# A change to a kernel

A Trainium2 kernel in raw Bass. Each change is traced through the code before it is run; then its result is given, and at the end why.

## The inputs

From the reference program:

~~~python
D_MODEL = 1024
BATCH = 1
SEQ = 512
DEPTH = 2
HEAD_DIM = 64
GROUP_HEADS = 4
GROUP_WIDTH = GROUP_HEADS * HEAD_DIM
N_GROUPS = 4
MIX_WIDTH = N_GROUPS * GROUP_WIDTH
BLOCK = 128
NEG_INF = -1e30
FOX_H = GROUP_HEADS
FOX_BIAS_INIT = 3.0
MLA_H = GROUP_HEADS
MLA_Q_RANK = D_MODEL // 4
MLA_KV_RANK = D_MODEL // 8
MLA_NOPE = HEAD_DIM
MLA_ROPE = HEAD_DIM // 2
MLA_V = HEAD_DIM
ROPE_THETA = 10000.0
SB_H = GROUP_HEADS
SWA_H = GROUP_HEADS
SWA_KV_H = 2
WINDOW = 128
D_FF = ((8 * D_MODEL + 767) // 768) * 256
ALPHA = (2.0 * DEPTH) ** 0.25
BETA = (8.0 * DEPTH) ** -0.25
SPLIT_SIZES = (
    FOX_H * HEAD_DIM, FOX_H * HEAD_DIM, FOX_H * HEAD_DIM, FOX_H,
    MLA_Q_RANK, MLA_KV_RANK, MLA_ROPE,
    SB_H * HEAD_DIM, SB_H * HEAD_DIM, SB_H * HEAD_DIM,
    SWA_H * HEAD_DIM, SWA_KV_H * HEAD_DIM, SWA_KV_H * HEAD_DIM,
)
IN_WIDTH = sum(SPLIT_SIZES)
MIX_WIDTH_2 = D_MODEL
DA_WIDTH = MIX_WIDTH_2 // 2
SC_WIDTH = MIX_WIDTH_2 // 4
DA_HEAD_DIM = 64
Q_BLOCK = 128
def setup_inputs(seed=0):
    out = dict(first_inputs(seed))
    for name, value in second_inputs(seed + 1).items():
        if name != "x":
            out[name + "_2"] = value
    return out
def setup_inputs(seed=0):
    import zlib
    import numpy as np
    out = dict(_drawn_inputs(seed))
    spreads = {}
    factors = {'fox_b_f': 26.392,
     'mla_g_q': 8.0,
     'mla_g_kv': 4.183,
     'swa_sinks': 3.68,
     'mix_g': 2.832,
     'ffn1_norm_2': 4.28,
     'lam_k1_2': 5.857,
     'lam_k2_2': 8.0,
     'subln_gain_2': 20.45,
     'lru_conv_b_2': 13.626,
     'lru_ba_2': 170.939,
     'lru_bx_2': 64.0,
     'ffn2_norm_2': 6.345,
     'final_norm_2': 21.102,
     'mix_norm_2': 3.077,
     'lru_wa_2': 3.109}
    for name, (base, spread) in spreads.items():
        noise = np.random.default_rng([zlib.crc32(name.encode()), seed]).standard_normal(out[name].shape)
        drawn = base * np.exp(spread * noise) if base else spread * noise
        out[name] = __import__('jax').numpy.asarray(drawn.astype(out[name].dtype))
    for name, factor in factors.items():
        out[name] = (out[name] * factor).astype(out[name].dtype)
    return out
~~~

## The kernel

This version passes the check below. Parts that the changes do not touch are left out, as marked.

~~~python
from contextlib import ExitStack, contextmanager
import math
import numpy as np
import concourse.bass as bass
from concourse import mybir
F32 = mybir.dt.float32
F32R = mybir.dt.float32r
ALU = mybir.AluOpType
ACT = mybir.ActivationFunctionType
AX = mybir.AxisListType
P = 128
D = 1024
S = 512
DEPTH = 2
HD = 64
DC = D // P
TT = S // P
FF = 2816
FC = FF // P
# ... lines 20 to 23 left out
SLOTS = 4
UNIT = 8 * P
# ... lines 26 to 33 left out
C2 = dict(ffn1=0, mix=8, ffn2=16, sc_w=24, lru_w=30, lru_b=38, ba=40, bx=42, lam=44, subln=46,
          final=47, lq1=55, lk1=56, lq2=57, lk2=58)
# ... lines 36 to 40 left out
LN_HALVED = dict(ln1=DC - 2, ln2=DC - 1)
LN_SOURCE = dict(ln1=("wo",), ln2=("ffn", "down"))
def ln_parts(tag):
    first = LN_HALVED[tag]
# ... lines 45 to 52 left out
GROUP_ITEMS = 2 * TT
# ... lines 54 to 59 stand in the diff
    item = item_at(n)
# ... lines 61 to 63 left out
def turned_at(i):
    return i * (i + 1) // 2
def group_at(n, behind):
    g, at = divmod(n - GROUP_ITEMS - behind, GROUP_ITEMS)
# ... lines 68 to 71 left out
        lo, hi = max(m * T5W, bank * S), min((m + 1) * T5W, (bank + 1) * S)
# ... lines 73 to 101 left out
        for key in mine:
# ... lines 103 to 106 left out
    def done(self, key, n=1):
        assert key not in self.events, (self.name, key)
        self.total += n
        self.events[key] = [self.total, {}]
        self.open[-1].append(key)
        self.counts.found[self.name] = self.events
        return self.sem, n
    def number(self, key, rounds=None):
# ... lines 115 to 117 left out
        value, loops = known[self.name][key]
# ... lines 119 to 122 left out
    def after(self, key, rounds=None):
        return self.sem, self.number(key, rounds)
# ... lines 125 to 130 left out
        (start, _), (later, loops) = known[self.name][first], known[self.name][again]
        name, _, i = self.counts.loops[-1]
# ... lines 133 to 135 left out
    def slot(self, key, depth):
        if not self.counts.known:
            return 0
        value, loops = self.counts.known[self.name][key]
        assert all(each % depth == 0 for each, _ in loops.values()), (self.name, key, loops)
        return (value - self.credit - 1) % depth
def build(nc, t, known):
    counts = Counts(known)
    loop = counts.loop
    with ExitStack() as ctx:
        def sb(name, shape, dt=F32):
            return ctx.enter_context(nc.sbuf_tensor(name, shape, dt))
        def overlay(*entries):
            with ExitStack() as scope:
                return [scope.enter_context(nc.sbuf_tensor(*entry)) for entry in entries]
        counts.signals = []
        def signal(name, credit=0):
            s = Signal(counts, ctx.enter_context(nc.semaphore(name)), name, credit)
            counts.signals.append(s)
            return s
        resid = sb("resid", [P, DC, S])
# ... lines 157 to 159 left out
        ident = sb("ident", [P, P])
# ... lines 161 to 163 left out
        ones = sb("ones", [P, P])
        zero = sb("zero", [P, 2])
        par1 = sb("par1", [P, N1])
        par2 = sb("par2", [P, N2 + 2])
        small = sb("small", [P, 128])
        cum = sb("cum", [4, S])
        sb("to_line", [P, 8])
        scale_by, diag = overlay(("scale_by", [P, S], F32), ("diag", [P, 4 * TT, P], F32))
        aug_k, aug_q = overlay(("aug_k", [P, S], F32R), ("aug_q", [P, 4, S], F32R))
        ln_shift, ln_sum, ln_squares, ln_square = overlay(
# ... lines 174 to 183 stand in the diff
         lat_hi, lat_lo) = overlay(
# ... lines 185 to 189 left out
        _, probs, probs_t = overlay(("kept_through_attention", [P, 30, S], F32), ("probs", [P, 8, S], F32),
# ... lines 191 to 205 stand in the diff
            ("bucket_r", [P, T5W], F32R), ("t5_row", [P, 8, T5W], F32))
# ... lines 207 to 209 left out
        bank_s = [ctx.enter_context(nc.psum_tensor(f"bank_s{i}", [P, S], F32)) for i in range(4)]
        stat_bank = bank_s[3]
# ... lines 212 to 216 left out
        rel_in = signal("rel_in")
# ... lines 218 to 223 stand in the diff
        hi_split = signal("hi_split")
        w_split = signal("w_split", SLOTS)
        w_used = signal("w_used", SLOTS)
        sums = signal("sums")
        scores_ready = signal("scores_ready")
        turned = signal("turned")
        a_read = signal("a_read", 2)
        s_read = signal("s_read", 4)
        x_hi = signal("x_hi")
        squared = signal("squared")
        rooted = signal("rooted")
# ... lines 235 to 237 left out
        v_read = signal("v_read", 2)
        x_lo = signal("x_lo")
        value = signal("value")
        centered = signal("centered")
        scaled = signal("scaled")
        diag_ready = signal("diag_ready")
# ... lines 244 to 247 left out
        dve_step = signal("dve_step")
# ... lines 249 to 271 left out
                    pool.wait_ge(w_used.sem, w_split.before(("unit", u))[1])
                    pool.tensor_tensor(zero[:, 1:2], zero[:, 0:1], zero[:, 0:1], ALU.add)
                    pool.tensor_copy(w_hi[:, u, :], raw[:, u, :]).then_inc(*hi_split.done(("unit", u)))
# ... lines 275 to 278 left out
        def _(pe):
            def a_bank(key):
                pe.wait_ge(*a_read.before(key))
                return bank_a[a_read.slot(key, 2)]
            def v_bank(key):
                pe.wait_ge(*v_read.before(key))
                return bank_v[v_read.slot(key, 2)]
# ... lines 286 to 288 left out
            def unit(key):
                pe.wait_ge(w_split.sem, w_used.number(key))
                return w_used.slot(key, SLOTS)
            def mm3(out, lhs_hi, lhs_lo, rhs_hi, rhs_lo, first, last):
                pe.matmul(out, lhs_hi, rhs_hi, start=first, stop=False)
                pe.matmul(out, lhs_hi, rhs_lo, start=False, stop=False)
                return pe.matmul(out, lhs_lo, rhs_hi, start=False, stop=last)
            def w_tile(u, k, n=P):
                return w_hi[:, u, k * n:(k + 1) * n], w_lo[:, u, k * n:(k + 1) * n]
# ... lines 298 to 305 left out
            def is_split(tag):
                return lambda c: x_lo.after((tag, c))
# ... lines 308 to 321 left out
            def token_sums(key, source, n=0, bank=stat_bank):
                for tile in range(TT):
                    mm = pe.matmul(bank[:, n + tile:n + tile + 1], source[:, tile * P:(tile + 1) * P],
                                   ones[:, 0:1], start=True, stop=True, skip_group_check=True)
                mm.then_inc(*sums.done(key))
            def spread(tag, groups=1, diagonal=diag):
                for g in range(groups):
                    pe.wait_ge(*diag_ready.after((tag, g)))
                    pe.matmul(bank_s[g][:, :], ones[:, :], diagonal[:, g * TT:(g + 1) * TT, :], start=True, stop=True
                              ).then_inc(*sums.done((tag, "spread", g)))
# ... lines 332 to 334 left out
            def early_sums(tag, ready, source):
                pe.wait_ge(*ready)
                token_sums((tag, "sum"), source, 0, a_bank(tag))
# ... lines 338 to 425 left out
            def turn(key, source, n):
                pe.wait_ge(*probs_ready.after(key))
                b = a_bank(key)
# ... lines 429 to 453 stand in the diff
                values_of = dict(fox=lambda j, h: fox_v[:, j, half(h)], mla=lambda j, h: mla_v[:, j, half(h)],
                                 stick=lambda j, h: sw_v[:, j, half(h)],
                                 swa=lambda j, h: sw_v[:, j, 256 + h // 2 * HD:256 + (h // 2 + 1) * HD])[tag]
                for h in PAIRS[tag][p]:
                    pe.wait_ge(*a_read.after((tag, h, TT - 1)))
# ... lines 459 to 546 left out
            def attention():
                scores = dict(fox=fox_scores, mla=mla_scores, stick=stick_scores, swa=swa_scores)
                for n in range(len(STREAM) + TURN_LAG + 1):
# ... lines 550 to 558 left out
                    if item_at(m):
                        tag, p, i = item_at(m)
                        for k, h in enumerate(PAIRS[tag][p]):
# ... lines 562 to 571 stand in the diff
                    n, cut = (i + 1) * P, slice(i * P, (i + 1) * P)
                    lo = max(i - 1, 0) * P
                    banks = s_banks([("diff", h, i, m) for m in range(2)])
                    for m, b in enumerate(banks):
                        pe.matmul(b[:, 0:n], mix2[half(m), h, cut], da_k[half(m), h, 0:n], start=True, stop=True)
                    for m, b in enumerate(banks):
                        pe.matmul(b[:, lo:n], ident_r[:, :], t5_hi[:, 2 * h + m, 256 - (n - lo):256],
                                  start=False, stop=True, skip_group_check=True)
# ... lines 580 to 589 stand in the diff
            pe.wait_ge(*dve_step.after("rel_lo"))
# ... lines 591 to 644 left out
            with loop(pe, "layer2", DEPTH):
# ... lines 646 to 653 left out
                for n in range(2):
# ... lines 655 to 690 stand in the diff
        @block.scalar
        def _(act):
            def a_bank(key):
                return bank_a[a_read.slot(key, 2)]
            def split_hi(tag, c, source, dest=xn_hi):
                act.activation(dest[:, c, :], source, ACT.Copy).then_inc(*x_hi.done((tag, c)))
            def split_hi_half(tag, c, s, source):
                act.activation(xn_hi[:, c, HALVES[s]], source, ACT.Copy).then_inc(*x_hi.done((tag, c, s)))
            def square(key, source, out):
                act.activation(out, source, ACT.Square).then_inc(*squared.done(key))
            def root(tag, groups):
                act.wait_ge(*dve_step.after((tag, "var")))
                act.activation(small[:, 16:16 + groups * TT], small[:, 0:groups * TT], ACT.Sqrt
                               ).then_inc(*rooted.done(tag))
            def copy_bank(key, ready, out, rows=slice(0, P), n=S, func=ACT.Copy, **kw):
                act.wait_ge(*ready.after(key))
                act.activation(out, a_bank(key)[rows, 0:n], func, **kw).then_inc(*a_read.done(key))
            def apply_norm(tag, groups, per, dest):
                for c in range(groups * per):
                    last = c % per == per - 1
                    act.wait_ge(*(scaled if last else value).after((tag, c)))
                    split_hi(tag, c, work[:, c % 4, :], dest)
# ... lines 713 to 716 left out
            def keep_sums(key, g):
                act.wait_ge(*sums.after((key, "sum")))
                act.activation(small[:, g * TT:(g + 1) * TT], a_bank(key)[:, 0:TT], ACT.Copy).then_inc(*a_read.done(key))
# ... lines 720 to 785 left out
            def exp_item(key, slot, n, item):
                act.wait_ge(*row_max.after(key))
# ... lines 788 to 802 stand in the diff
                tag, p, i = item_at(m)
                lo, n = first_block(tag, i), i + 1 - first_block(tag, i)
# ... lines 805 to 918 left out
            act.wait_ge(*par2_in.after("first"))
            act.wait_ge(*x_lo.after(("ln2", DC - 1, 1)))
            gained("first", C2["ffn1"], lambda c: None)
            with loop(act, "layer2", DEPTH) as l:
# ... lines 923 to 929 stand in the diff
                    copy_bank(("lg", n), w_used, lru_g[:, n, :])
                for n in range(2):
                    copy_bank(("scc", n), w_used, sc_c[:, n, :])
# ... lines 933 to 940 stand in the diff
                act.activation(small[:, 96:98], lam, ACT.Abs).then_inc(*act_step.done("lam_abs"))
                act.wait_ge(*act_step.after("lam_abs"))
# ... lines 943 to 950 stand in the diff
                                  bias=par2[:, C2[column] + c:C2[column] + c + 1])
                act.wait_ge(*a_read.after(("gate", "i", 1)))
                act.wait_ge(*dve_step.after("s8"))
                for c in range(2):
                    act.activation(lru_a[:, c, :], gate_r[:, c, :], ACT.Exp, scale=small[:, 104 + c:105 + c]
                                   ).then_inc(*act_step.done(("lru_a", c)))
                    act.activation(gate_r[:, c, :], gate_r[:, c, :], ACT.Tanh, scale=small[:, 102 + c:103 + c]
                                   ).then_inc(*act_step.done(("tanh", c)))
                for c in range(2):
                    act.wait_ge(*dve_step.after(("mult2", c)))
                    act.activation(gate_r[:, c, :], gate_r[:, c, :], ACT.Sqrt).then_inc(*act_step.done(("mult", c)))
# ... lines 962 to 988 stand in the diff
                ffn_scaled("ffn2", "rms3")
                act.wait_ge(*par2_in.after("next"))
                gained("next", C2["ffn1"], lambda c: act.wait_ge(*v_read.after(("ffn2", "down", c))))
            root("final", 1)
        @block.vector
        def _(dve):
            def v_bank(key):
                return bank_v[v_read.slot(key, 2)]
            def step(ins, key):
                ins.then_inc(*dve_step.done(key))
                dve.wait_ge(*dve_step.after(key))
            def split_lo(tag, c, source, hi=xn_hi, lo=xn_lo):
                dve.wait_ge(*x_hi.after((tag, c)))
                dve.tensor_tensor(lo[:, c, :], source, hi[:, c, :].bitcast(F32), ALU.subtract
                                  ).then_inc(*x_lo.done((tag, c)))
# ... lines 1004 to 1014 left out
            def inverse_root(tag, groups, n, eps, source=stat_bank):
                dve.tensor_scalar(small[:, 0:groups * TT], source[:, 0:groups * TT], 1.0 / n, eps,
                                  ALU.mult, ALU.add).then_inc(*dve_step.done((tag, "var")))
                inverse(tag, groups)
# ... lines 1019 to 1058 left out
            def times_factor(out, signalled, ready, source=None):
                dve.wait_ge(*ready)
                dve.tensor_tensor(out, out if source is None else source, scale_by[:, :], ALU.mult).then_inc(*signalled)
# ... lines 1062 to 1123 left out
                dve.tensor_tensor(work[:, 3, :], resid[:, 0, :], resid[:, 1, :], ALU.add).then_inc(*added.done((tag, "first")))
# ... lines 1125 to 1363 left out
            with loop(dve, "layer2", DEPTH):
# ... lines 1365 to 1376 left out
                for c in range(2):
# ... lines 1378 to 1380 left out
                    for d in (1, 2, 3):
                        ins = dve.scalar_tensor_tensor(out=xr[:, c, d:S], in0=lru_x[:, c, 0:S - d], scalar=w(3 - d),
                                                       in1=xr[:, c, d:S], op0=ALU.mult, op1=ALU.add)
                        step(ins, ("lconv", c, d) if d < 3 else ("xr", c))
                for n in range(2):
                    key = ("scx", n)
                    times_factor(sc_c[:, n, :], dve_step.done(("scc", n)), a_read.after(("scc", n)))
                    times_factor(sc_x[:, n, :], v_read.done(key), w_used.after(key), v_bank(key)[:, :])
# ... lines 1389 to 1404 stand in the diff
                dve.wait_ge(*act_step.after("lam_exp"))
# ... lines 1406 to 1420 left out
                dve.tensor_scalar(small[:, 126:127], small[:, 68:69], par2[:, N2:N2 + 1], None, ALU.subtract
# ... lines 1422 to 1432 stand in the diff
                    step(dve.tensor_scalar(lru_x[:, c, :], gate_r[:, c, :], 1.0, None, ALU.add), ("t1", c))
# ... lines 1434 to 1439 stand in the diff
                    step(dve.tensor_tensor(xr[:, c, :], xr[:, c, :], gate_r[:, c, :], ALU.mult), ("b", c))
# ... lines 1441 to 1443 left out
                    dve.tensor_tensor(mix2[:, 6 + c, :], lru_x[:, c, :], lru_g[:, c, :], ALU.mult
                                      ).then_inc(*dve_step.done(("mix2", 6 + c)))
                for tile in (1, 3):
# ... lines 1447 to 1453 stand in the diff
                            key, k = ("diff", h, i, m), 32 + 2 * (n % 8) + m
# ... lines 1455 to 1457 left out
                    if 1 <= n <= len(heads):
                        h, i = heads[n - 1]
                        w, k, slot = (i + 1) * P, 2 * ((n - 1) % 8), (n - 1) % 4 * 2
                        dve.wait_ge(*s_read.after(("diff", h, i, 1)))
# ... lines 1462 to 1465 left out
                                               None, ALU.mult), ("p0", h, i))
# ... lines 1467 to 1485 stand in the diff
                dve.wait_ge(*par2_in.after("next"))
                down("ffn2", lambda c: gained_lo("next", C2["ffn1"], c))
            factor("final")
            for c in range(DC):
                dve.scalar_tensor_tensor(out=resid[:, c, :], in0=resid[:, c, :], scalar=col(par2, C2, "final", c),
                                         in1=scale_by[:, :], op0=ALU.mult, op1=ALU.mult).then_inc(*scaled.done(("final", c)))
# ... lines 1492 to 1494 left out
def _proj_units(w):
    return [_cols_unit(w[:, c:c + P]) for c in range(0, w.shape[1], P)]
def _row_units(w):
    per = UNIT // w.shape[1]
    return [w[n * per * P:(n + 1) * per * P].reshape(per, P, -1).transpose(1, 0, 2).reshape(P, UNIT)
            for n in range(DC // per)]
# ... lines 1501 to 1508 left out
def _units(a):
# ... lines 1510 to 1516 left out
        first = np.zeros((D, P), np.float32)
# ... lines 1518 to 1536 left out
        out += _proj_units(wo) + _ffn_units(a["w_gate"][l], a["w_up"][l], a["w_down"][l])
# ... lines 1538 to 1546 stand in the diff
    return np.stack(out).reshape(UNITS // SLOTS, SLOTS, P, UNIT)
def _parameters(a):
    pairs = [0, 2, 1, 3]
    par1 = np.zeros((DEPTH, P, N1), np.float32)
    par2 = np.zeros((DEPTH + 1, P, N2 + 2), np.float32)
    lru_w = np.zeros((DEPTH, P, 4, P), np.float32)
# ... lines 1553 to 1582 left out
    par2[DEPTH] = par2[DEPTH - 1]
    return par1, par2, lru_w
def _tables():
    at = np.arange(P)
# ... lines 1587 to 1605 left out
    return dict(ident=np.eye(P, dtype=f32), mask=causal, strict=strict,
                bucket_of=bucket_of, rope=np.ascontiguousarray(rope), alibi=np.ascontiguousarray(alibi))
def arrays(inputs):
    a = {k: np.asarray(v) for k, v in inputs.items()}
    par1, par2, lru_w = _parameters(a)
# ... lines 1611 to 1613 left out
def program(nc, ins):
    t = {name: nc.dram_tensor(f"in_{name}", a.shape, F32, kind="ExternalInput").ap() for name, a in ins.items()}
    t["out"] = nc.dram_tensor("out_0", (P, DC, S), F32, kind="ExternalOutput").ap()
    rows = nc.dram_tensor("t5_rows", (8, P, T5W), F32, kind="Internal")
# ... lines 1618 to 1623 left out
    ins = arrays(inputs)
# ... lines 1625 to 1633 left out
~~~

## The check

Each version is built for the chip and then run in the instruction-level simulator with its race detector on. The run must end, and the outputs must be finite and agree with the reference within bounds. A version can fail by a data race, a semaphore race, a deadlock, NaN or inf, wrong values, a read of memory that it has not written, or a refusal by the build. The simulator fills memory that was never written with NaN and refuses most reads of bytes that still belong to an earlier tile.

## Change 1, to the kernel above

~~~diff
--- before.py
+++ after.py
@@ -54,6 +54,22 @@
 FILLERS = (("sq", 0), ("sq", 1), ("sk", 0), ("sk", 1), ("sv", 0), ("sv", 1), ("sv", 2), ("sv", 3),
            ("wq", 0), ("wq", 1), "wk")
 OUT_CHUNK = dict(fox=0, mla=2, stick=4, swa=6)
+DIFF_ITEMS = [(h, i) for h in range(4) for i in range(TT)]
+DIFF_LAG = 2
+DIFF_FILLERS = ((("k2", 1), 0, 2), (("q2", 2), 2, 4), (("k2", 2), 4, 6), (("q2", 3), 6, 8), (("k2", 3), 8, 10),
+                (("scb", 0), 10, 13), (("scb", 1), 13, 16))
+OPEN_ENDS = 3
+EARLY_CHUNKS = ((6, 7), (4, 5))
+def diff_filler_chunks(n):
+    for key, begin, end in DIFF_FILLERS:
+        if begin <= n < end:
+            at = [DC * k // (end - begin) for k in range(end - begin + 1)]
+            return key, range(at[n - begin], at[n - begin + 1])
+    return None, ()
+def diff_filler_ended(n):
+    return next((key for key, _, end in DIFF_FILLERS if end == n), None)
+def head_ending_at(n):
+    return DIFF_ITEMS[n][0] if 0 <= n < len(DIFF_ITEMS) and DIFF_ITEMS[n][1] == TT - 1 else None
 def item_at(n):
     return STREAM[n] if 0 <= n < len(STREAM) else None
 def pair_ending_at(n):
@@ -174,10 +190,10 @@
             ("ln_shift", [P, S], F32), ("ln_sum", [P, S], F32), ("ln_squares", [P, S], F32),
             ("ln_square", [P, 2, S], F32))
         tails, = overlay(("tails", [P, 4, S], F32))
+        _, t5_lo = overlay(("factor_kept", [P, S], F32), ("t5_lo", [P, 8, 256], F32R))
         sb("place_of_factors", [P, 5 * S])
         work = sb("work", [P, 4, S])
         xn_hi, xn_lo = overlay(("xn_hi", [P, DC, S], F32R), ("xn_lo", [P, DC, S], F32R))
-        probs2_t, probs2 = overlay(("probs2_t", [P, 2, TT, S], F32), ("probs2", [P, 8, S], F32))
         sb("place_of_xn", [P, 2 * DC * S])
         h_hi, h_lo = overlay(("h_hi", [P, FC, S], F32R), ("h_lo", [P, FC, S], F32R))
         (qmix, fox_k, fox_v, sb_k, sw_v, swa_k, mla_q, mla_k, mla_v, alibi, cq, rope,
@@ -191,15 +207,19 @@
                                     ("probs_t", [P, 2, turned_at(TT), P], F32))
         lat_diag = qmix[:, 4:6, :].rearrange("p c (t k) -> p (c t) k", k=P)
         group_squares = fox_k
-        (mix2, da_k, da_v, sc_c, sc_x, sc_b, lru_x, lru_g, xr, gate_r, gate_i, lru_a, lru_w, t5_hi, t5_lo) = overlay(
-            ("mix2", [P, DC, S], F32), ("da_k", [P, 4, S], F32), ("da_v", [P, TT, S], F32),
-            ("sc_c", [P, 2, S], F32), ("sc_x", [P, 2, S], F32), ("sc_b", [P, 2, S], F32),
-            ("lru_x", [P, 2, S], F32), ("lru_g", [P, 2, S], F32), ("xr", [P, 2, S], F32),
-            ("gate_r", [P, 2, S], F32), ("gate_i", [P, 2, S], F32), ("lru_a", [P, 2, S], F32),
-            ("lru_w", [P, 4, P], F32), ("t5_hi", [P, 8, 256], F32R),
-            ("t5_lo", [P, 8, 256], F32R))
-        _, mix_hi, mix_lo = overlay(("mix2_again", [P, DC, S], F32), ("mix_hi", [P, DC, S], F32R),
-                                    ("mix_lo", [P, DC, S], F32R))
+        mix2, mix_hi, mix_lo_place, probs2, probs2_t, t5_hi, gate_i = overlay(
+            ("mix2", [P, DC, S], F32), ("mix_hi", [P, DC, S], F32R), ("mix_lo", [P, DC, S], F32R),
+            ("probs2", [P, 8, S], F32), ("probs2_t", [P, 2, turned_at(TT), P], F32), ("t5_hi", [P, 8, 256], F32R),
+            ("gate_i", [P, 2, S], F32))
+        _, da_k, _, da_v, _, sc_c, sc_x, lru_x, lru_g, xr, gate_r, _, _, mix_lo_heads = overlay(
+            ("mix2_again", [P, DC, S], F32), ("da_k", [P, 4, S], F32), ("mix_hi_late", [P, 4, S], F32),
+            ("da_v", [P, TT, S], F32), ("mix_lo_late", [P, 4, S], F32), ("sc_c", [P, 2, S], F32),
+            ("sc_x", [P, 2, S], F32), ("lru_x", [P, 2, S], F32), ("lru_g", [P, 2, S], F32), ("xr", [P, 2, S], F32),
+            ("gate_r", [P, 2, S], F32), ("gap", [P, S], F32), ("t5_hi_again", [P, 8, 256], F32),
+            ("mix_lo_heads", [P, 3, S], F32R))
+        lru_a, lru_w = work[:, 0:2, :], work[:, 2, :].rearrange("p (m k) -> p m k", k=P)
+        def mix_lo_of(c):
+            return mix_lo_heads[:, c, :] if c < 3 else mix_lo_place[:, c, :]
         bucket_of, rel, rel_far, rel_rows, rel_hi, rel_lo, bucket_r, t5_row = overlay(
             ("bucket_of", [P, T5W], F32), ("rel", [P, 8], F32), ("rel_far", [P, 8], F32),
             ("rel_rows", [P, 8, P], F32), ("rel_hi", [P, 8, P], F32R), ("rel_lo", [P, 8, P], F32R),
@@ -218,6 +238,7 @@
         x_in = [signal(f"x_in{c}") for c in range(DC)]
         par_in = signal("par_in")
         par2_in = signal("par2_in")
+        lru_in = signal("lru_in")
         t5_out = signal("t5_out")
         out_done = signal("out_done")
         fills = signal("fills")
@@ -429,25 +450,7 @@
                 for j in range(n):
                     mm = pe.transpose(b[:, j * P:(j + 1) * P], source[:, j * P:(j + 1) * P], ident[:, :])
                 mm.then_inc(*turned.done(key))
-            def attend(items, scores, turn_item, finish, extra=None):
-                lag = 3
-                for n in range(len(items) + lag + 1):
-                    if n < len(items):
-                        scores(items[n])
-                    if lag <= n < len(items) + lag:
-                        turn_item(n - lag)
-                    if n > lag and items[n - lag - 1][1] == TT - 1:
-                        finish(items[n - lag - 1][0])
-                    if extra:
-                        extra(n)
-            heads = [(h, i) for h in range(4) for i in range(TT)]
-            def values(tag, h, v, pt):
-                pe.wait_ge(*a_read.after((tag, h, TT - 1)))
-                b = v_bank((tag, "out", h))
-                for j in range(TT):
-                    mm = pe.matmul(b[:, j * P:S], v(j, h), pt[:, h % 2, j, j * P:S],
-                                   start=(j == 0), stop=True, skip_group_check=True)
-                mm.then_inc(*sums.done((tag, "out", h)))
+            heads = DIFF_ITEMS
             def half(n):
                 return slice(n * HD, (n + 1) * HD)
             def pair_values(tag, p):
@@ -562,10 +565,6 @@
                             turn((tag, h, i), probs[:, (2 * m + k) % 8, :], i + 1 - first_block(tag, i))
                     if group_at(n, 5):
                         early_sums(group_at(n, 5), added.after((group_at(n, 5), "squares")), group_squares[:, 0, :])
-            def head_sums(n):
-                h = n // 4 - 2
-                if n % 4 == 1 and h in (0, 1):
-                    early_sums(("subln", h), squared.after(("subln", h)), work[:, h, :])
             def diff():
                 def scores(item):
                     h, i = item
@@ -580,10 +579,84 @@
                         pe.matmul(b[:, lo:n], ident_r[:, :], t5_lo[:, 2 * h + m, 256 - (n - lo):256],
                                   start=False, stop=True, skip_group_check=True
                                   ).then_inc(*scores_ready.done(("diff", h, i, m)))
-                attend(heads, scores,
-                       lambda n: turn(("diff", *heads[n]), probs2[:, n % 4 * 2, :], heads[n][1] + 1),
-                       lambda h: values("diff", h, lambda j, h: da_v[:, j, h * P:(h + 1) * P], probs2_t),
-                       lambda n: head_sums(n))
+                def head_values(h):
+                    pe.wait_ge(*a_read.after(("diff", h, TT - 1)))
+                    b = v_bank(("diff", "out", h))
+                    for i in range(TT):
+                        for j in range(i + 1):
+                            mm = pe.matmul(b[:, i * P:(i + 1) * P], da_v[:, j, h * P:(h + 1) * P],
+                                           probs2_t[:, h % 2, turned_at(i) + j, :], start=(j == 0), stop=(j == i),
+                                           skip_group_check=True)
+                    mm.then_inc(*sums.done(("diff", "out", h)))
+                def filler(n):
+                    key, chunks = diff_filler_chunks(n)
+                    if key is None:
+                        return
+                    if 0 in chunks:
+                        filler_bank[key] = v_bank(key)
+                    u = unit(key) if 0 in chunks else w_used.slot(key, SLOTS)
+                    for c in chunks:
+                        mm = mm3(filler_bank[key][:, :], *w_tile(u, c), xn_hi[:, c, :], xn_lo[:, c, :], c == 0, c == DC - 1)
+                    if DC - 1 in chunks:
+                        mm.then_inc(*w_used.done(key))
+                banks = {}
+                def end_chunks(c, ks):
+                    u = w_used.slot(("wout", c), SLOTS)
+                    for k in ks:
+                        if c == 0:
+                            pe.wait_ge(*x_lo.after(("subln", k)))
+                        mm = mm3(banks[c][:, :], *w_tile(u, k), mix_hi[:, k, :], mix_lo_of(k), k == EARLY_CHUNKS[0][0], k == 3)
+                    return mm
+                def open_end(c):
+                    unit(("wout", c))
+                    banks[c] = stat_bank if c == 2 else v_bank(("wout", c))
+                def head_row(h):
+                    pe.wait_ge(*diag_ready.after(("headrow", h)))
+                    if h == 3:
+                        pe.wait_ge(*value.after(("subln", 0)))
+                    pe.matmul(bank_s[h % 3][:, :], ones[:, :], diag[:, h * TT:(h + 1) * TT, :], start=True, stop=True
+                              ).then_inc(*sums.done(("headrow", h)))
+                ready = {0: a_read.after(("v2", 2)), 1: v_read.after(("k2", 1)), 2: v_read.after(("k2", 2)),
+                         3: v_read.after(("k2", 3))}
+                for n in range(len(heads) + DIFF_LAG + 1):
+                    if n < len(heads):
+                        h, i = heads[n]
+                        if i == 0:
+                            pe.wait_ge(*ready[h])
+                        scores(heads[n])
+                    if head_ending_at(n - DIFF_LAG - 1) is not None:
+                        head_values(head_ending_at(n - DIFF_LAG - 1))
+                    filler(n)
+                    if DIFF_LAG <= n < len(heads) + DIFF_LAG:
+                        m = n - DIFF_LAG
+                        turn(("diff", *heads[m]), probs2[:, m % 4 * 2, :], heads[m][1] + 1)
+                    h = n // 4 - 2
+                    if n % 4 == 0 and h >= 0:
+                        early_sums(("subln", h), squared.after(("subln", h)), work[:, h, :])
+                    if n == len(heads):
+                        open_end(0)
+                    if n in (len(heads), len(heads) + 1):
+                        end_chunks(0, EARLY_CHUNKS[n - len(heads)])
+                for h in range(3):
+                    if h == 0:
+                        pe.wait_ge(*s_read.after(("diff", 3, TT - 1, 1)))
+                    head_row(h)
+                open_end(1)
+                end_chunks(1, EARLY_CHUNKS[0] + EARLY_CHUNKS[1])
+                early_sums(("subln", 3), squared.after(("subln", 3)), work[:, 3, :])
+                end_chunks(0, range(3))
+                end_chunks(1, range(3))
+                head_row(3)
+                open_end(2)
+                end_chunks(2, EARLY_CHUNKS[0] + EARLY_CHUNKS[1] + (0, 1, 2))
+                for c in range(OPEN_ENDS):
+                    end_chunks(c, (3,)).then_inc(*w_used.done(("wout", c)))
+                for c in range(OPEN_ENDS, DC):
+                    u = unit(("wout", c))
+                    b = v_bank(("wout", c))
+                    for k in range(DC):
+                        mm = mm3(b[:, :], *w_tile(u, k), mix_hi[:, k, :], mix_lo_of(k), k == 0, k == DC - 1)
+                    mm.then_inc(*w_used.done(("wout", c)))
             pe.sem_inc(w_used.sem, SLOTS)
             pe.wait_ge(*fills.after("ones"))
             pe.wait_ge(*rel_in.after("bucket_of"))
@@ -655,36 +728,28 @@
                     project(("scc", n), a_bank)
                 for n in range(2):
                     project(("scx", n), v_bank)
-                for n in range(2):
-                    project(("scb", n), a_bank)
                 pe.wait_ge(*dve_step.after("lam_products"))
                 pe.matmul(stat_bank[:, 0:2], ones[0:HD, :], small[0:HD, 64:66], start=True, stop=True
                           ).then_inc(*sums.done("lam_sums"))
-                for n in range(4):
-                    project(("q2", n), a_bank)
-                pe.wait_ge(*par_in.after("tables2"))
-                for n in range(4):
-                    if n % 2 == 0:
-                        c = n // 2
-                        pe.wait_ge(*dve_step.after(("xr", c)))
-                        for m, name in enumerate("ri"):
-                            b = a_bank(("gate", name, c))
-                            pe.matmul(b[:, :], lru_w[:, 2 * m + c, :], xr[:, c, :], start=True, stop=True
-                                      ).then_inc(*sums.done(("gate", name, c)))
-                    project(("k2", n), v_bank)
+                for c in range(2):
+                    pe.wait_ge(*lru_in.after("lru_w"))
+                    pe.wait_ge(*dve_step.after(("xr", c)))
+                    for m, name in enumerate("ri"):
+                        b = a_bank(("gate", name, c))
+                        pe.matmul(b[:, :], lru_w[:, 2 * m + c, :], xr[:, c, :], start=True, stop=True
+                                  ).then_inc(*sums.done(("gate", name, c)))
+                project(("q2", 0), v_bank)
+                project(("k2", 0), v_bank)
                 project_rows("v2", 4, S)
                 for n in range(2):
                     unit(("pad", n))
                     pe.matmul(stat_bank[:, 2:4], ones[:, :], ones[:, 0:2], start=True, stop=True
                               ).then_inc(*w_used.done(("pad", n)))
-                pe.wait_ge(*dve_step.after(("q2", 3)))
+                project(("q2", 1), v_bank)
+                pe.wait_ge(*v_read.after(("k2", 0)))
+                pe.wait_ge(*v_read.after(("v2", 3)))
+                pe.wait_ge(*dve_step.after("t5_lo"))
                 diff()
-                for h in (2, 3):
-                    pe.wait_ge(*squared.after(("subln", h)))
-                    token_sums((("subln", h), "sum"), work[:, h, :], h * TT)
-                spread("subln", 4)
-                for c in range(DC):
-                    project(("wout", c), v_bank, is_split("subln") if c == 0 else None, mix_hi, mix_lo)
                 ffn("ffn2", is_split("rms3"), ("rms3", None))
             square_sums("final", added.after(("next", DC - 1)))
             spread("final")
@@ -788,15 +853,14 @@
                 b = bank_s[s_read.slot(key, 4)]
                 act.activation(slot[:, 0:n], b[:, 0:n], ACT.Exp, bias=small[:, 32 + item:33 + item],
                                accum_out=small[:, 64 + item:65 + item]).then_inc(*s_read.done(key))
-            def keep_turned(tag, n, pt, blocks):
-                h, i = heads[n]
-                key = (tag, h, i)
+            def keep_turned(n):
+                h, i = DIFF_ITEMS[n]
+                key = ("diff", h, i)
                 if i == 0 and h >= 2:
-                    act.wait_ge(*sums.after((tag, "out", h - 2)))
+                    act.wait_ge(*sums.after(("diff", "out", h - 2)))
                 act.wait_ge(*turned.after(key))
-                lo = i + 1 - blocks
-                act.activation(pt[:, h % 2, lo:i + 1, i * P:(i + 1) * P],
-                               a_bank(key)[:, 0:blocks * P].rearrange("p (j q) -> p j q", q=P), ACT.Copy
+                act.activation(probs2_t[:, h % 2, turned_at(i):turned_at(i) + i + 1, :],
+                               a_bank(key)[:, 0:(i + 1) * P].rearrange("p (j q) -> p j q", q=P), ACT.Copy
                                ).then_inc(*a_read.done(key))
             heads = [(h, i) for h in range(4) for i in range(TT)]
             def keep_pair(m):
@@ -923,7 +987,7 @@
                 ffn_scaled("ffn1", "rms1")
                 gained("rms2", C2["mix"], lambda c: act.wait_ge(*v_read.after(("ffn1", "down", c))))
                 root("rms2", 1)
-                act.dma_start(lru_w[:, :, :], t["lru_w"][l]).then_inc(*par_in.done("lru_w", 16))
+                act.dma_start(lru_w[:, :, :], t["lru_w"][l]).then_inc(*lru_in.done("lru_w", 16))
                 t5 = da_v[:, :, :].rearrange("p t c -> p (t c)").rearrange("p (m k) -> p m k", k=256)
                 act.dma_start(t5, t["t5_skewed"]).then_inc(*par_in.done("tables2", 16))
                 for n in range(2):
@@ -933,8 +997,6 @@
                 for n in range(2):
                     act.wait_ge(*value.after(("lg", n)))
                     act.activation(lru_g[:, n, :], lru_g[:, n, :], ACT.Gelu_apprx_tanh).then_inc(*act_step.done(("gelu", n)))
-                for n in range(2):
-                    copy_bank(("scb", n), w_used, sc_b[:, n, :])
                 act.wait_ge(*par_in.after("tables2"))
                 act.activation(t5_hi[:, :, :], t5, ACT.Copy).then_inc(*act_step.done("t5_hi"))
                 lam = par2[:, C2["lam"]:C2["lam"] + 2]
@@ -943,8 +1005,6 @@
                 act.activation(small[:, 98:100], small[:, 96:98], ACT.Exp, scale=-1.0).then_inc(*act_step.done("lam_exp"))
                 act.wait_ge(*sums.after("lam_sums"))
                 act.activation(small[:, 66:68], stat_bank[:, 0:2], ACT.Exp).then_inc(*act_step.done("lam_sums"))
-                for n in range(4):
-                    copy_bank(("q2", n), w_used, mix2[:, n, :])
                 for c in range(2):
                     for name, dest, column in (("r", gate_r, "ba"), ("i", gate_i, "bx")):
                         copy_bank(("gate", name, c), sums, dest[:, c, :], func=ACT.Sigmoid,
@@ -962,27 +1022,44 @@
                 act.wait_ge(*dve_step.after("t5_lo"))
                 for tile in (0, 2):
                     copy_bank(("v2", tile), sums, da_v[:, tile, :], scale=small[:, tile:tile + 1])
-                for n in range(len(heads) + 3):
+                def subln_square(h):
+                    act.wait_ge(*v_read.after(("diff", "out", h)))
+                    square(("subln", h), mix2[:, h, :], work[:, h, :])
+                def head_root(first, n):
+                    cols = slice(first * TT, (first + n) * TT)
+                    act.wait_ge(*dve_step.after(("headvar", first)))
+                    act.activation(small[:, 16 + cols.start:16 + cols.stop], small[:, cols], ACT.Sqrt
+                                   ).then_inc(*rooted.done(("head", first)))
+                def head_hi(h):
+                    act.wait_ge(*value.after(("subln", h)))
+                    split_hi("subln", h, work[:, h, :], mix_hi)
+                for n in range(len(heads) + DIFF_LAG):
                     if n < len(heads):
                         h, i = heads[n]
                         for m in range(2):
                             exp_item(("diff", h, i, m), probs2[:, n % 4 * 2 + m, :], (i + 1) * P, 2 * (n % 8) + m)
-                    if n >= 3:
-                        keep_turned("diff", n - 3, probs2_t, heads[n - 3][1] + 1)
+                    if n >= DIFF_LAG:
+                        keep_turned(n - DIFF_LAG)
+                    if n in (2, 3):
+                        act.wait_ge(*dve_step.after(("mix2", n + 4)))
+                        split_hi("subln", n + 4, mix2[:, n + 4, :], mix_hi)
+                    if n in (14, 17):
+                        c = {14: 4, 17: 5}[n]
+                        act.wait_ge(*v_read.after(("scb", c - 4)))
+                        split_hi("subln", c, mix2[:, c, :], mix_hi)
+                    if head_ending_at(n - DIFF_LAG - 2) is not None:
+                        subln_square(head_ending_at(n - DIFF_LAG - 2))
                     h = n // 4 - 2
-                    if h in (0, 1) and n % 4 == 0:
-                        act.wait_ge(*v_read.after(("diff", "out", h)))
-                        square(("subln", h), mix2[:, h, :], work[:, h, :])
-                    if h in (0, 1) and n % 4 == 1:
+                    if n % 4 == 0 and h >= 0:
                         keep_sums(("subln", h), h)
-                for h in (2, 3):
-                    act.wait_ge(*v_read.after(("diff", "out", h)))
-                    square(("subln", h), mix2[:, h, :], work[:, h, :])
-                root("subln", 4)
-                apply_norm("subln", 4, 1, mix_hi)
-                for c in range(4, DC):
-                    act.wait_ge(*dve_step.after(("mix2", c)))
-                    split_hi("subln", c, mix2[:, c, :], mix_hi)
+                    if n == len(heads):
+                        head_root(0, 3)
+                subln_square(3)
+                for h in range(3):
+                    head_hi(h)
+                keep_sums(("subln", 3), 3)
+                head_root(3, 1)
+                head_hi(3)
                 gained("rms3", C2["ffn2"], lambda c: act.wait_ge(*v_read.after(("wout", c))))
                 act.wait_ge(*x_lo.after(("rms3", DC - 1)))
                 act.dma_start(par2[:, :], t["par2"][l + 1]).then_inc(*par2_in.done("next", 16))
@@ -1389,16 +1466,6 @@
                     dve.wait_ge(*dve_step.after(("scc", n)))
                     dve.wait_ge(*v_read.after(key))
                     step(dve.tensor_tensor(sc_x[:, n, :], sc_c[:, n, :], sc_x[:, n, :], ALU.mult), ("sc", n))
-                for c in range(2):
-                    w = lambda k: par2[:, C2["sc_w"] + 2 * k + c:C2["sc_w"] + 2 * k + c + 1]
-                    step(dve.tensor_scalar(sc_c[:, c, :], sc_x[:, c, :], w(2), None, ALU.mult), ("conv", c, 0))
-                    for d in (1, 2):
-                        step(dve.scalar_tensor_tensor(out=sc_c[:, c, d:S], in0=sc_x[:, c, 0:S - d], scalar=w(2 - d),
-                                                      in1=sc_c[:, c, d:S], op0=ALU.mult, op1=ALU.add), ("conv", c, d))
-                    times_factor(sc_b[:, c, :], dve_step.done(("scb", c)), a_read.after(("scb", c)))
-                    dve.wait_ge(*dve_step.after(("scb", c)))
-                    dve.tensor_tensor(mix2[:, 4 + c, :], sc_c[:, c, :], sc_b[:, c, :], ALU.mult
-                                      ).then_inc(*dve_step.done(("mix2", 4 + c)))
                 dve.wait_ge(*act_step.after("t5_hi"))
                 t5 = da_v[:, :, :].rearrange("p t c -> p (t c)").rearrange("p (m k) -> p m k", k=256)
                 dve.tensor_tensor(t5_lo[:, :, :], t5, t5_hi[:, :, :].bitcast(F32), ALU.subtract).then_inc(*dve_step.done("t5_lo"))
@@ -1422,11 +1489,11 @@
                                   ).then_inc(*dve_step.done("neg_lam"))
                 step(dve.tensor_scalar(small[:, 127:128], col(par2, C2, "subln"), par2[:, N2 + 1:N2 + 2], None, ALU.mult),
                      "subln")
-                for n in range(4):
-                    dve.wait_ge(*a_read.after(("q2", n)))
-                    dve.scalar_tensor_tensor(out=mix2[:, n, :], in0=mix2[:, n, :], scalar=HD ** -0.5, in1=scale_by[:, :],
-                                             op0=ALU.mult, op1=ALU.mult).then_inc(*dve_step.done(("q2", n)))
-                for n in range(4):
+                def keep_q(n):
+                    dve.wait_ge(*w_used.after(("q2", n)))
+                    dve.scalar_tensor_tensor(out=mix2[:, n, :], in0=v_bank(("q2", n))[:, :], scalar=HD ** -0.5,
+                                             in1=scale_by[:, :], op0=ALU.mult, op1=ALU.mult).then_inc(*v_read.done(("q2", n)))
+                def keep_k(n):
                     times_factor(da_k[:, n, :], v_read.done(("k2", n)), w_used.after(("k2", n)), v_bank(("k2", n))[:, :])
                 for c in range(2):
                     dve.wait_ge(*act_step.after(("tanh", c)))
@@ -1434,6 +1501,8 @@
                     step(dve.reciprocal(lru_x[:, c, :], lru_x[:, c, :]), ("t2", c))
                     step(dve.scalar_tensor_tensor(out=gate_r[:, c, :], in0=gate_r[:, c, :], scalar=2.0,
                                                   in1=lru_x[:, c, :], op0=ALU.mult, op1=ALU.mult), ("mult2", c))
+                keep_q(0)
+                keep_k(0)
                 for c in range(2):
                     step(dve.tensor_tensor(xr[:, c, :], xr[:, c, :], gate_i[:, c, :], ALU.mult), ("ix", c))
                     dve.wait_ge(*act_step.after(("mult", c)))
@@ -1447,7 +1516,52 @@
                     dve.wait_ge(*(sums.after(("v2", 1)) if tile == 1 else w_used.after(("v2", "unit", 3))))
                     dve.tensor_scalar(da_v[:, tile, :], v_bank(("v2", tile))[:, :], small[:, tile:tile + 1], None, ALU.mult
                                       ).then_inc(*v_read.done(("v2", tile)))
-                for n in range(len(heads) + 5):
+                def short_conv(c):
+                    w = lambda k: par2[:, C2["sc_w"] + 2 * k + c:C2["sc_w"] + 2 * k + c + 1]
+                    step(dve.tensor_scalar(sc_c[:, c, :], sc_x[:, c, :], w(2), None, ALU.mult), ("conv", c, 0))
+                    for d in (1, 2):
+                        step(dve.scalar_tensor_tensor(out=sc_c[:, c, d:S], in0=sc_x[:, c, 0:S - d], scalar=w(2 - d),
+                                                      in1=sc_c[:, c, d:S], op0=ALU.mult, op1=ALU.add), ("conv", c, d))
+                    step(dve.tensor_tensor(mix2[:, 4 + c, :], sc_c[:, c, :], scale_by[:, :], ALU.mult), ("conv", c))
+                def keep_diff_filler(key):
+                    name, n = key
+                    if name == "q2":
+                        keep_q(n)
+                    elif name == "k2":
+                        keep_k(n)
+                    else:
+                        dve.wait_ge(*w_used.after(key))
+                        dve.tensor_tensor(mix2[:, 4 + n, :], v_bank(key)[:, :], mix2[:, 4 + n, :], ALU.mult
+                                          ).then_inc(*v_read.done(key))
+                def late_lo(c):
+                    dve.wait_ge(*x_hi.after(("subln", c)))
+                    dve.tensor_tensor(mix_lo_of(c), mix2[:, c, :], mix_hi[:, c, :].bitcast(F32), ALU.subtract
+                                      ).then_inc(*x_lo.done(("subln", c)))
+                def head_variance(first, n):
+                    cols = slice(first * TT, (first + n) * TT)
+                    dve.wait_ge(*a_read.after(("subln", first + n - 1)))
+                    dve.tensor_scalar(small[:, cols], small[:, cols], 1.0 / P, 1e-5, ALU.mult, ALU.add
+                                      ).then_inc(*dve_step.done(("headvar", first)))
+                def head_diagonals(first, n):
+                    cols = slice(first * TT, (first + n) * TT)
+                    dve.wait_ge(*rooted.after(("head", first)))
+                    step(dve.reciprocal(small[:, cols], small[:, 16 + cols.start:16 + cols.stop]), ("headrstd", first))
+                    for h in range(first, first + n):
+                        for j in range(h * TT, (h + 1) * TT):
+                            ins = dve.tensor_scalar(diag[:, j, :], ident[:, :], small[:, j:j + 1], None, ALU.mult)
+                        ins.then_inc(*diag_ready.done(("headrow", h)))
+                def head_apply(h):
+                    dve.wait_ge(*sums.after(("headrow", h)))
+                    dve.scalar_tensor_tensor(out=work[:, h, :], in0=mix2[:, h, :], scalar=small[:, 127:128],
+                                             in1=bank_s[h % 3][:, :], op0=ALU.mult, op1=ALU.mult).then_inc(*value.done(("subln", h)))
+                def head_lo(h):
+                    dve.wait_ge(*x_hi.after(("subln", h)))
+                    dve.tensor_tensor(mix_lo_of(h), work[:, h, :], mix_hi[:, h, :].bitcast(F32), ALU.subtract
+                                      ).then_inc(*x_lo.done(("subln", h)))
+                keep_q(1)
+                for n in range(len(heads) + DIFF_LAG + 2):
+                    if diff_filler_ended(n):
+                        keep_diff_filler(diff_filler_ended(n))
                     if n < len(heads):
                         h, i = heads[n]
                         for m in range(2):
@@ -1467,19 +1581,32 @@
                         dve.scalar_tensor_tensor(out=probs2[:, slot, 0:w], in0=probs2[:, slot + 1, 0:w],
                                                  scalar=small[:, 97 + k:98 + k], in1=probs2[:, slot, 0:w],
                                                  op0=ALU.mult, op1=ALU.add).then_inc(*probs_ready.done(("diff", h, i)))
-                    if n >= 5 and heads[n - 5][1] == TT - 1:
-                        h = heads[n - 5][0]
+                    h = head_ending_at(n - DIFF_LAG - 2)
+                    if h is not None:
                         keep(("diff", "out", h), sums, mix2[:, h, :])
-                dve.wait_ge(*a_read.after(("subln", 1)))
-                dve.wait_ge(*sums.after((("subln", 3), "sum")))
-                step(dve.tensor_copy(small[:, 2 * TT:4 * TT], stat_bank[:, 2 * TT:4 * TT]), ("subln", "sums"))
-                inverse_root("subln", 4, P, 1e-5, small)
-                apply_norm("subln", 4, 1, lambda c: mix2[:, c, :], lambda c: small[:, 127:128], mix_hi, mix_lo)
-                for c in range(4, DC):
-                    split_lo("subln", c, mix2[:, c, :], mix_hi, mix_lo)
+                    if n in (3, 5):
+                        short_conv((n - 3) // 2)
+                    if n in (4, 6):
+                        late_lo(6 + (n - 4) // 2)
+                    if n == 15:
+                        late_lo(4)
+                    if n == len(heads):
+                        head_variance(0, 3)
+                    if n == len(heads) + 1:
+                        head_diagonals(0, 3)
+                        late_lo(5)
+                for h in range(3):
+                    head_apply(h)
+                for h in range(3):
+                    head_lo(h)
+                head_variance(3, 1)
+                head_diagonals(3, 1)
+                head_apply(3)
+                head_lo(3)
                 for c in range(DC):
                     dve.wait_ge(*w_used.after(("wout", c)))
-                    dve.tensor_tensor(resid[:, c, :], resid[:, c, :], v_bank(("wout", c))[:, :], ALU.add
+                    b = stat_bank if c == 2 else v_bank(("wout", c))
+                    dve.tensor_tensor(resid[:, c, :], resid[:, c, :], b[:, :], ALU.add
                                       ).then_inc(*v_read.done(("wout", c)))
                     gained_lo("rms3", C2["ffn2"], c)
                 ffn_scaled("ffn2", "rms3")
@@ -1538,9 +1665,11 @@
     for l in range(DEPTH):
         q, k, v, b, c, x, lx, lg = np.split(a["w_in_2"][l], [512, 1024, 1536, 1792, 2048, 2304, 2560], axis=1)
         out += _ffn_units(a["ffn1_gate_2"][l], a["ffn1_up_2"][l], a["ffn1_down_2"][l])
-        for w in (lg, lx, c, x, b, q, k):
+        for w in (lg, lx, c, x):
             out += _proj_units(w)
-        out += _row_units(v) + [np.zeros((P, UNIT), np.float32)] * 2
+        q, k = _proj_units(q), _proj_units(k)
+        out += [q[0], k[0]] + _row_units(v) + [np.zeros((P, UNIT), np.float32)] * 2
+        out += [q[1], k[1], q[2], k[2], q[3], k[3]] + _proj_units(b)
         out += _proj_units(a["w_out_2"][l])
         out += _ffn_units(a["ffn2_gate_2"][l], a["ffn2_up_2"][l], a["ffn2_down_2"][l])
     assert len(out) == UNITS
~~~

### Trace

1. Hunks in order.
- Constants: `DIFF_ITEMS`, `DIFF_LAG = 2`, fillers k2/q2/scb with begin/end trips, early chunks.
- Overlays: `t5_lo` moves over the factor area; `probs2` and `probs2_t` move into the h area, in one overlay with `gate_i` and `t5_hi`; a second overlay holds `da_k`, `da_v`, `sc_c`, `sc_x`, `lru_x`, `lru_g`, `xr`, `gate_r` and `mix_lo_heads`. `lru_a` and `lru_w` become views of `work`. `sc_b` goes.
- Signal `lru_in` is new.
- PE: `attend`, `values` and `head_sums` go; `diff()` gains fillers, head rows and early output chunks in `v_bank` and `stat_bank`.
- PE layer: scb, q2 and k2 projections are reordered; new waits stand before `diff()`.
- ACT: `keep_turned` is packed; `subln_square`, `head_root` and `head_hi` are new; the q2 and scb bank copies go.
- DVE: the convolution leaves its place before `t5_lo` and becomes `short_conv` inside the diff loop; `late_lo`, `head_variance`, `head_diagonals`, `head_apply` and `head_lo` are new.
- Host: the weight unit order changes.

2. Weight order. Host: lg, lx, c, x, q0, k0, v rows (4), 2 pads, q1, k1, q2, k2, q3, k3, b0, b1, w_out. PE: scx, gates, `("q2", 0)`, `("k2", 0)`, v2, pads, `("q2", 1)`, then fillers k2 1, q2 2, k2 2, q2 3, k2 3, scb 0, scb 1, then wout 0, 1, 2 and on. `open_end(0)` falls at n=16, after filler scb 1, whose last trip is 15. The orders agree.

3. Filler chunks. For `(("scb", 0), 10, 13)`, `at` = [0, 2, 5, 8], so the trips take 2, 3 and 3 chunks. For a two-trip filler `at` = [0, 4, 8]. All eight chunks are covered and `DC - 1` falls in the last trip.

4. Layout of the h area in units of S floats (2048 B). First overlay: mix2 0-8, mix_hi 8-16, mix_lo_place 16-24, probs2 24-32, probs2_t 2·10·128 = 2560 floats = 5 units at 32-37, t5_hi 37-41, gate_i 41-43. Second overlay: mix2_again 0-8, da_k 8-12, late 12-16, da_v 16-20, late 20-24, sc_c 24-26, sc_x 26-28, lru_x 28-30, lru_g 30-32, xr 32-34, gate_r 34-36, gap 36-37, t5_hi_again 37-41, mix_lo_heads 41-44. The end is 44, equal to h_hi plus h_lo (22 + 22), so nothing overflows.

5. `probs2` slot k lies at unit 24+k. Thus slots 0,1 are `sc_c[:, 0..1]`, slots 2,3 are `sc_x[:, 0..1]`, slots 4,5 are `lru_x` and slots 6,7 are `lru_g`. Are those four dead before the first `exp_item`?

6. lru_x and lru_g: their last reads are in the `mix2[:, 6 + c, :]` product, which DVE issues before the diff loop. ACT's `exp_item` begins with `act.wait_ge(*row_max.after(key))`, and row_max is signalled by DVE inside the loop. Between those instructions DVE passes waits on its own steps and on `v2` results, and the slots 4-7 are reached only at n=2 and n=3, after further row_max values. This pair closes at the row_max wait.

7. sc_x and sc_c: `sc_x` is formed before the loop by the step `("sc", n)`, but it is read by `short_conv`, called at `if n in (3, 5): short_conv((n - 3) // 2)`. ACT writes `probs2[:, n % 4 * 2 + m, :]` over `(i + 1) * P` columns. Trip n=0 writes slots 0,1 columns 0:128. Trip n=1 (h=0, i=1) writes slots 2,3 columns 0:256, which are `sc_x[:, 0, 0:256]` and `sc_x[:, 1, 0:256]`. The products needed by the convolution are destroyed there.

8. Trip n=3 on DVE: row maxima of item 3, then the combination of item 2 after `s_read.after(("diff", h, i, 1))`, then `short_conv(0)`. It reads unit 26 (slot 2), where columns 0:256 now hold item 1's combined probabilities. The value is wrong but the order is fixed: exp of item 1 was awaited at trip 2, and exp of item 5, the next writer of slot 2, waits for a row_max that DVE signals later. Its write to slot 0 meets PE's `turn` of item 0, issued at PE trip 2 ahead of item 3's scores; matmuls complete in program order, and DVE's row maxima need those scores, so that closes too. The first convolution gives wrong finite numbers and no race.

9. Trip n=5: DVE signals row_max of item 5 (h=1, i=1), then combines item 4, then runs `short_conv(1)`. `5 % 4 * 2 = 2`, so ACT's exps of item 5 write `probs2[:, 2, 0:256]` and `probs2[:, 3, 0:256]`. Slot 3 is `sc_x[:, 1, :]`, which `short_conv(1)` reads in three instructions. ACT is released by row_max alone, before those reads are issued; DVE's awaited s_read is item 4's. Is there any later ACT wait on the convolution before the exp? At n=5 ACT does exp of item 5 first and `keep_turned(3)` after; the `mix2` waits stand at n 2 and 3 and concern chunks 6 and 7. ACT's first wait that covers the chunk 5 convolution is `v_read.after(("scb", c - 4))` at n=17. Nothing orders the write and the read.

10. `t5_lo` shares S..5S with `diag`. `head_diagonals(0, 3)` at n=17 waits `rooted.after(("head", 0))`, which ACT posts at n=16 after the exp of item 15, itself behind the last score matmuls. That overlap is safe. `mix_hi` 0..2 over `da_k` is written in `head_hi` after the same point, and `mix_lo_of(3)` at unit 19 over `da_v` tile 3 is written after `("diff", "out", 3)` was kept. `mix_lo_heads` over `gate_i` is written long after the `("ix", c)` reads.

11. `head_row(h)` writes `bank_s[h % 3]`. PE waits `s_read.after(("diff", 3, TT - 1, 1))` before h=0, and `value.after(("subln", 0))` before reusing bank 0 for h=3. `stat_bank` for wout 2 opens after those exps as well. These close.

12. Ranking. The overlap of `sc_x` with `probs2` corrupts the short convolution on every schedule, which by itself would be wrong values at the end. The unordered pair at trip 5, ACT's exp into slot 3 against DVE's read of `sc_x[:, 1, :]`, is in the synchronisation itself and would be met during the run, before any comparison of outputs. The forecast is a data race in SBUF; wrong values are the alternative should the detector not report the pair.

Verdict before the run: it fails with a data race (chance of passing: 5 in 100).

### Result

The version read memory that it had not written, or went out of bounds.

~~~text
RuntimeError: Attempt to read data for sbuf tensor sc_x (id: 69) accessed memory that's potentially conflicting with
  - probs2 (line 166, 
~~~

## Trying a fix

Steps 7 and 9 found it: `sc_x` (id 69) is read over `probs2` (line 166; message cut after it). `sc_c` shares slots 0 and 1 likewise. Both need bytes idle until trip 14; units 12-14 and 20-22 are, and using them keeps the convolution inside the loop.

~~~diff
--- before.py
+++ after.py
@@ -212,8 +212,9 @@
             ("probs2", [P, 8, S], F32), ("probs2_t", [P, 2, turned_at(TT), P], F32), ("t5_hi", [P, 8, 256], F32R),
             ("gate_i", [P, 2, S], F32))
-        _, da_k, _, da_v, _, sc_c, sc_x, lru_x, lru_g, xr, gate_r, _, _, mix_lo_heads = overlay(
-            ("mix2_again", [P, DC, S], F32), ("da_k", [P, 4, S], F32), ("mix_hi_late", [P, 4, S], F32),
-            ("da_v", [P, TT, S], F32), ("mix_lo_late", [P, 4, S], F32), ("sc_c", [P, 2, S], F32),
-            ("sc_x", [P, 2, S], F32), ("lru_x", [P, 2, S], F32), ("lru_g", [P, 2, S], F32), ("xr", [P, 2, S], F32),
+        _, da_k, sc_c, _, da_v, sc_x, _, _, lru_x, lru_g, xr, gate_r, _, _, mix_lo_heads = overlay(
+            ("mix2_again", [P, DC, S], F32), ("da_k", [P, 4, S], F32), ("sc_c", [P, 2, S], F32),
+            ("mix_hi_late", [P, 2, S], F32), ("da_v", [P, TT, S], F32), ("sc_x", [P, 2, S], F32),
+            ("mix_lo_late", [P, 2, S], F32), ("probs2_early", [P, 4, S], F32),
+            ("lru_x", [P, 2, S], F32), ("lru_g", [P, 2, S], F32), ("xr", [P, 2, S], F32),
             ("gate_r", [P, 2, S], F32), ("gap", [P, S], F32), ("t5_hi_again", [P, 8, 256], F32),
             ("mix_lo_heads", [P, 3, S], F32R))
~~~

`sc_c` now shares bytes only with `mix_hi` chunks 4 and 5, which ACT writes after the `scb` results that follow both convolutions; `sc_x` shares with low chunks 4 and 5, written by DVE itself from trip 15. Placeholders keep every other offset and the total of 44 units. No semaphore count moves. The risk left is a second fault that this early read error hid, in the large unprinted parts or the later head stages. Chance of passing: 85 in 100.

The patched version passed the check.

The message and the pass together bear out that `sc_x` could not stay over `probs2` while `short_conv` reads it inside the loop; the patched version was not run on a chip. The patch cures the fault and keeps the convolution in the loop. "Both need bytes idle until trip 14" is false: `sc_x` is last read at trip 5, and `sc_c` is rewritten before each read. "`sc_c` now shares bytes only with" is false too: `h_hi` covers units 0-22.

## Why change 1 failed

The check decides the case: the simulator refuses most reads of bytes that still belong to an earlier tile, this DVE read of `sc_x` among them, and item 1's exps had written theirs before trip 3. The refused instruction is likely the first `tensor_scalar` of `short_conv(0)`. Before the change, `probs2` lay over the `xn_hi` and `xn_lo` area, and the convolution ran before the diff loop. A chip would be harmed (not run): by the code, the products are overwritten before use, so the convolution comes out wrong.

The trace in hindsight. Step 12 went wrong. Steps 5, 7 and 8 had found the named pair and shown that the overwrite comes before the read on every schedule. Step 8's conclusion, that the first convolution "gives wrong finite numbers and no race", is false in this check as to the numbers: the read itself is refused. Step 12 then called it "wrong values at the end" and put the trip 5 race above it. The stated rule on reads was never applied to the trip 3 read, and a certain fault at trip 3 precedes a possible one at trip 5.

Step 9 has a false detail: it calls the n=17 wait the first ACT wait covering the chunk 5 convolution. `v_read.after(("scb", 0))` at n=14 already covers it, since DVE signals it at trip 13, and ACT's wait for item 6's `row_max` covers it earlier still, since DVE signals that at trip 6. Item 5's exp remains unordered with `short_conv(1)` on the printed lines. That race was not reported, and the patched version does not have it, because its `sc_x` no longer shares bytes with `probs2`.

To carry over. When a read is moved into a loop that reuses its buffer under another tensor's name, compare the trip of the first overwrite with the trip of the read. If the overwrite certainly comes first, apply the simulator's ownership rule before forecasting wrong values or a later race.
